# A change to a kernel

A Trainium2 kernel in raw Bass. Each change is traced through the code before it is run; then its result is given, and at the end why.

## The inputs

From the reference program:

~~~python
D_MODEL = 1024
BATCH = 1
SEQ = 256
DEPTH = 2
N_HEADS_A = 8
HEAD_DIM_A = 64
D_A = N_HEADS_A * HEAD_DIM_A
ATTN_PATTERNS = ((128, 1), (512, 4), (2048, 16))
ATTN_BLOCK = 128
NUM_BUCKETS = 32
MAX_DISTANCE = 2048
N_HEADS_M = 4
HEAD_DIM_M = 128
D_M = N_HEADS_M * HEAD_DIM_M
CONV_K = 4
MLSTM_CHUNK = 128
P_IN = 3 * D_A + 2 * D_M
D_FF = 2816
N_EXPERTS = 8
TOP_K = 2
D_FF_E = 3584
N_DENSE = (DEPTH + 1) // 2
N_MOE = DEPTH // 2
ALPHA = (2.0 * DEPTH) ** 0.25
BETA = (8.0 * DEPTH) ** -0.25
LN_EPS = 1e-5
CONV_CH = D_MODEL // 4
CONV_WIDTH = 31
MOBA_HEADS = 4
MOBA_HEAD_DIM = D_MODEL // 16
MOBA_WIDTH = MOBA_HEADS * MOBA_HEAD_DIM
MOBA_BLOCK = 256
MOBA_TOPK = 3
MOBA_Q_CHUNK = 64
GLA_HEADS = 4
GLA_WIDTH = D_MODEL // 2
GLA_DV = GLA_WIDTH // GLA_HEADS
GLA_DK = GLA_DV // 2
GLA_GATE_RANK = 16
GLA_TAU = 16.0
GLA_CHUNK = 32
MIX_WIDTH = CONV_CH + MOBA_WIDTH + GLA_WIDTH
FFN_CONV_WIDTH = 3
NORM_EPS = 1e-6
NEG_INF = -1e30
COL_A = 2 * CONV_CH
COL_B = 3 * MOBA_WIDTH
def setup_inputs(seed=0):
    out = dict(first_inputs(seed))
    for name, value in second_inputs(seed + 1).items():
        if name != "x":
            out[name + "_2"] = value
    return out
def setup_inputs(seed=0):
    import zlib
    import numpy as np
    out = dict(_drawn_inputs(seed))
    spreads = {}
    factors = {'b_gate': 8.0,
     'conv_b': 2.947,
     'm_norm_g': 6.485,
     'router_b': 7.921,
     'conv_b_2': 2.705,
     'conv_ln_b_2': 6.216,
     'gla_gate_b_2': 2.734,
     'ffn_conv_b_2': 3.057}
    for name, (base, spread) in spreads.items():
        noise = np.random.default_rng([zlib.crc32(name.encode()), seed]).standard_normal(out[name].shape)
        drawn = base * np.exp(spread * noise) if base else spread * noise
        out[name] = __import__('jax').numpy.asarray(drawn.astype(out[name].dtype))
    for name, factor in factors.items():
        out[name] = (out[name] * factor).astype(out[name].dtype)
    return out
~~~

## The kernel

This version passes the check below. Parts that the changes do not touch are left out, as marked.

~~~python
from contextlib import ExitStack
import numpy as np
import concourse.bass as bass
from concourse import mybir
ALU = mybir.AluOpType
ACT = mybir.ActivationFunctionType
F32 = mybir.dt.float32
F32R = mybir.dt.float32r
BF16 = mybir.dt.bfloat16
I32 = mybir.dt.int32
AX_X = mybir.AxisListType.X
P = 128
TT = 2
S = TT * P
D = 1024
KC = D // P
HALF = 512
NEG = -1e30
ALPHA = 4.0 ** 0.25
# ... lines 20 to 23 left out
HM, HDM = 4, 128
# ... lines 25 to 28 left out
E_N, D_FF_E = 8, 3584
# ... lines 30 to 33 left out
GCH = 32
# ... lines 35 to 44 left out
MOE_STEPS = D_FF_E // HALF
# ... lines 46 to 50 left out
MOE_UNIT0 = LAYER1_UNITS + MIX1_UNITS
# ... lines 52 to 62 stand in the diff
MERGE_UNITS = tuple((kind, c) for kind, n in (("ga", 4), ("gm", 4), ("a", 2), ("m", 2)) for c in range(n))
# ... lines 64 to 75 left out
OUT2_ROWS = (2, 3, 1, 0)
# ... lines 77 to 83 stand in the diff
BUCKET_W = 384
def constants():
    parts = {}
    def put(name, value):
        parts[name] = np.ascontiguousarray(np.broadcast_to(value, (P, np.shape(value)[-1] if np.ndim(value) else P)),
                                           dtype=np.float32)
# ... lines 90 to 100 left out
    put("causal", np.where(dist >= 0, 0.0, NEG))
    put("glamask", (p // GCH == j // GCH) & (p <= j))
# ... lines 103 to 108 stand in the diff
    exact = BUCKETS // 2
    log_b = exact + (np.log(np.maximum(u, exact).astype(np.float32) / exact) / np.log(2048 / exact)
# ... lines 111 to 116 left out
class Count:
    def __init__(self, const, terms=()):
        self.const, self.terms = const, tuple(terms)
    def __add__(self, n):
        if isinstance(n, Count):
            return Count(self.const + n.const, self.terms + n.terms)
        return Count(self.const + n, self.terms)
    def __mul__(self, n):
        return Count(self.const * n, [(r, k * n) for r, k in self.terms])
    def loop(self, register, step):
        if isinstance(register, int):
            return Count(self.const + register * step, self.terms)
        return Count(self.const, self.terms + ((register, step),))
    def value(self, scale=1, plus=0):
        out = self.const * scale + plus
        for register, k in self.terms:
            out = register * (k * scale) + out
        return out
    def turns(self, ring):
        assert all(k % ring == 0 for _, k in self.terms)
        return Count(self.const // ring, [(r, k // ring) for r, k in self.terms])
# ... lines 138 to 145 left out
def spread(ap, axis, n):
    ap = ap.unsqueeze(axis)
    shape = list(ap.shape)
    shape[axis] = n
    return ap.to_broadcast(shape)
def build(nc, A, out):
    ctx = ExitStack()
    with ctx:
# ... lines 154 to 160 stand in the diff
        w_lo = sb("w_lo", [P, SPL, UW], F32R)
        x = sb("x", [P, TT, D])
# ... lines 163 to 174 left out
        stat = sb("stat", [P, 256])
# ... lines 176 to 181 left out
        K = {}
        def const_tile(name, group, scope=None):
# ... lines 184 to 190 left out
        ident, ones = K["ident"], K["ones"]
        with ExitStack() as b1:
# ... lines 193 to 240 left out
            with ExitStack() as s:
# ... lines 242 to 244 left out
                hT_lo = sb("hT_lo", [P, 2, 2, S], F32R, scope=s)
# ... lines 246 to 263 stand in the diff
            with ExitStack() as s:
# ... lines 265 to 306 left out
        ps = ctx.enter_context(nc.psum_tensor("ps", [P, 8, HALF], F32))
# ... lines 308 to 312 left out
        def bank(b, *shape):
            n = int(np.prod(shape))
            v = ps[:, b:b + -(-n // HALF), :].rearrange("p b n -> p (b n)")[:, 0:n]
            if len(shape) == 2:
                v = v.rearrange("p (a b) -> p a b", a=shape[0])
            if len(shape) == 3:
                v = v.rearrange("p (a b c) -> p a b c", a=shape[0], b=shape[1])
            return v
# ... lines 321 to 323 left out
        def _(sp):
            def load(u, src, width):
                slot = u.const % RAW
                sp.wait_ge(S_.lo_ready, u.value(plus=1))
                dst = raw[:, slot, 0:width].rearrange("p (k n) -> p k n", k=src.shape[1])
                sp.dma_start(dst, src).then_inc(raw_landed[slot], 16)
            def columns(w, c0, n):
                return w.rearrange("(k p) n -> p k n", p=P)[:, :, c0:c0 + n]
            def feed_forward(u, w13, w2, steps):
# ... lines 333 to 341 left out
                pairs = (steps - 1) // 2
# ... lines 343 to 359 left out
            def expert_step(item, e, before, j):
                _, at = moe_step(item, j)
                for i in range(2):
                    load(at + i, expert_up(e, j, 0, i), UW)
                for i in range(2):
# ... lines 365 to 370 stand in the diff
                    for j in range(EARLY, MOE_STEPS):
                        expert_step(item, e, e, j)
# ... lines 373 to 378 stand in the diff
            sp.dma_start(onehot_sb[:], A["onehot"]).then_inc(S_.table_loaded, 16)
            sp.dma_start(relrow[:], A["rel_bias"]).then_inc(S_.table_loaded, 16)
            sp.dma_start(x[:], A["x"][0].rearrange("(t p) d -> p t d", p=P)).then_inc(S_.x_loaded, 16)
            for L in range(2):
                u = Count(0).loop(L, LAYER1_UNITS)
                w_in, w_gate = A["w_in"][L], A["w_gate"][L]
                for n, c in enumerate(IN1_COLS):
# ... lines 386 to 392 left out
                    if (L, n) == (0, 3):
                        sp.dma_start(cst_init[:], A["const3"]).then_inc(S_.start_loaded, 16)
                        sp.dma_start(cst1[:], A["const1"]).then_inc(S_.start_loaded, 16)
# ... lines 396 to 411 left out
            sp.wait_ge(S_.extra_ready, 1)
            extra = sp.value_load(extra_sb[0:1, 0:1], min_val=0, max_val=1)
            with sp.If(extra == 1):
# ... lines 415 to 420 stand in the diff
            for i in range(2):
                load(block2_units(extra) + (i - 2), expert_down(E_N - 1, MOE_STEPS - 1, i), UW)
# ... lines 423 to 430 left out
            for h in range(2):
                sp.wait_ge(S_.result_ready, h + 1)
                sp.dma_start(out[0].rearrange("(t p) d -> p t d", p=P)[:, :, h * HALF:(h + 1) * HALF],
                             xn[:, :, h * HALF:(h + 1) * HALF]).then_inc(S_.result_stored, 16)
            sp.wait_ge(S_.result_stored, 32)
        @block.gpsimd
        def _(pool):
# ... lines 438 to 443 left out
            pool.dma_start(bias_rows.rearrange("(h n) -> h n", h=HA), bvec[:]).then_inc(S_.rows_stored, 16)
            pool.wait_ge(S_.rows_stored, 16)
            for L in range(2):
# ... lines 447 to 464 left out
                    pool.wait_ge(S_.conv1_done, 1)
# ... lines 466 to 471 stand in the diff
                    for l in range(2):
# ... lines 473 to 475 left out
                if L:
                    pool.dma_start(x_rows.rearrange("(t p) d -> p t d", p=P), x[:]).then_inc(S_.rows_stored, 16)
                pool.dma_start(norm_gb[:, 0, :], over(A["ln_g"][L, 1], D)).then_inc(S_.norm_loaded, 16)
                pool.dma_start(norm_gb[:, 1, :], over(A["ln_b"][L, 1], D)).then_inc(S_.norm_loaded, 16)
# ... lines 480 to 483 left out
            extra = pool.value_load(extra_sb[0:1, 0:1], min_val=0, max_val=1)
# ... lines 485 to 492 stand in the diff
                pool.wait_ge(S_.xn_ready, L * 4 + 12)
# ... lines 494 to 521 left out
            pool.dma_start(norm_gb[:, 0, :], over(A["final_g_2"], D)).then_inc(S_.norm2_loaded, 16)
        @block.tensor
        def _(pe):
# ... lines 525 to 589 left out
            def feed_forward(u, steps, count, hh, hl, sig, xT):
# ... lines 591 to 615 left out
                pairs = (steps - 1) // 2
# ... lines 617 to 659 left out
            def mixer1(L, u):
# ... lines 661 to 703 left out
                def scores(tile, h, b, col):
                    rows = slice(64 * (h % 2), 64 * (h % 2) + 64)
# ... lines 706 to 843 left out
            def router():
                for k in range(KC):
                    if k % 2 == 0:
                        pe.wait_ge(S_.xT_lo_ready, 12 + (9 + k // 2))
# ... lines 848 to 859 stand in the diff
                for t in range(TT):
                    m = pe.matmul(ps[:, 7, 0:8], ones, chosen[:, t], start=t == 0, stop=t == TT - 1)
                m.then_inc(S_.slots_psum, 1)
            def experts():
# ... lines 864 to 871 left out
                def token_sums(item):
                    pe.wait_ge(S_.pick_ready, item.value(plus=1))
                    for t in range(TT):
                        m = pe.matmul(ps[:, 0, 0:1], pick[:, t, :], K["token"][:, t:t + 1], start=t == 0, stop=t == TT - 1)
                    m.then_inc(S_.token_psum, 1)
# ... lines 877 to 882 left out
                def up(at, b, tokens=None):
                    for i in range(2):
                        w = unit_parts(at + i, 4, HALF)
                        if tokens is not None:
                            pe.wait_ge(S_.xg_lo_ready, tokens.value(2, 1 + i))
# ... lines 888 to 896 left out
                def down_half(w, i, h, first, last, buf=0):
                    hT = [v[:, buf].rearrange("p c n -> p (c n)") for v in (hT_hi, hT_lo)]
                    for c in range(2):
                        m = product(ps[:, 4 + h, :], [v[:, (2 * i + c) * P:(2 * i + c + 1) * P] for v in hT],
                                    [v[:, c, h * HALF:(h + 1) * HALF] for v in w], first and (i, c) == (0, 0), last and (i, c) == (1, 1))
                    return m
# ... lines 903 to 911 left out
                def last_down(at, n):
                    pe.wait_ge(S_.heT_lo_ready, n.value(plus=1))
                    w = [unit_parts(at, 2, D)]
# ... lines 915 to 921 stand in the diff
                    pe.wait_ge(S_.silue_ready, n.value(plus=1))
                    up(at, 6, item if j == 0 else None)
                    hidden_T(n + -1)
                    up(at + 2, 2)
# ... lines 926 to 987 stand in the diff
# ... lines 988 to 1014 left out
                def within_chunks():
                    pe.wait_ge(S_.qkg_ready, L + 1)
# ... lines 1017 to 1029 stand in the diff
                    for n in range(NCH - 1):
                        rows = slice(GCH * (n % 4), GCH * (n % 4) + GCH)
                        for c in range(2):
                            for half in range(2):
# ... lines 1034 to 1040 stand in the diff
                        rows = slice(64 * (h % 2), 64 * (h % 2) + 64)
                        m = pe.matmul(ps[:, banks[h % 2], (h // 2) * n:(h // 2) * n + n], qbT[rows, h // 2, tile * P:(tile + 1) * P],
                                      kbT[rows, h // 2, 0:n], start=True, stop=True)
                    m.then_inc(S_.scores2, 1)
                def gla_out(heads):
                    for h in heads:
                        rows = slice(64 * (h % 2), 64 * (h % 2) + 64)
# ... lines 1048 to 1146 left out
            extra = pe.value_load(extra_sb[0:1, 0:1], min_val=0, max_val=1)
# ... lines 1148 to 1152 left out
        def _(act):
# ... lines 1154 to 1158 left out
            def used(u):
                act.wait_ge(S_.unit_used, u.value(plus=SPL + 1))
# ... lines 1161 to 1199 left out
            def feed_forward(u, steps, count, hh, sig, gated, lead):
                def step(j, at, odd, dyn, first=False, led=False):
                    if not first:
                        if not led:
                            split(at + 1)
                        split(at + 2)
                    gated(at, odd, dyn, [at + (2 if first else 3)] + ([at + 3] if first and lead else []))
                    act.wait_ge(sig["h_ready"], dyn.value(plus=3))
                    act.activation(hh[:, odd], sig["h"][:, odd].rearrange("p (c n) -> p c n", c=2), ACT.Copy)\
                       .then_inc(sig["h_hi_ready"], 1)
                step(0, u, 0, count, True)
                pairs = (steps - 1) // 2
# ... lines 1212 to 1235 left out
            def mixer1(L, u):
# ... lines 1237 to 1291 left out
                act.activation(stat[:, 24:32], ps[:, 2, 8:16], ACT.Exp, scale=-1.0).then_inc(S_.am_ready, 1)
# ... lines 1293 to 1309 left out
                def pT_pair(pair):
                    for h in (2 * pair, 2 * pair + 1):
# ... lines 1312 to 1314 left out
                        act.activation(pT1[:, h % 2], bank(3 + h % 2, 3, P), ACT.Copy).then_inc(S_.pT1_ready, 1)
# ... lines 1316 to 1345 left out
                for b in range(4):
                    act.wait_ge(S_.merged_ready, L * 4 + b + 1)
                    act.activation(xT_hi[:, 2 * b:2 * b + 2, :], ga[:, 2 * b:2 * b + 2, :], ACT.Copy).then_inc(S_.xT_hi_ready, 1)
# ... lines 1349 to 1354 left out
                x_parts(L * 8 + 4, 0, beta(2 * L))
# ... lines 1356 to 1364 stand in the diff
                        act.wait_ge(S_.xg_psum, item.value(2, b + 1))
                        act.activation(xg_hi[:, 4 * b:4 * b + 4, :], bank(b, 4, P), ACT.Copy).then_inc(S_.xg_hi_ready, 1)
# ... lines 1367 to 1369 left out
                def hidden_part(n, buf=0):
                    act.wait_ge(S_.heT_psum, n.value(plus=1))
# ... lines 1372 to 1378 stand in the diff
                    split(at + 2)
                    if j == 1 and follows:
                        expert_out(at + -1)
                    split(at + 3)
                    split(at + 4)
# ... lines 1384 to 1398 stand in the diff
                split(Count(MOE_UNIT0 + 4))
                for j in range(1, EARLY):
                    step(Count(0), j, False)
                act.wait_ge(S_.extra_ready, 1)
                extra = act.value_load(extra_sb[0:1, 0:1], min_val=0, max_val=1)
# ... lines 1404 to 1410 left out
                for j in range(EARLY, MOE_STEPS):
                    step(item, j, leads=False)
                n, at = moe_step(item + 1, 0)
# ... lines 1414 to 1425 stand in the diff
                x_parts(L * 8 + 16, 4, scale=gain(2 * L))
# ... lines 1427 to 1438 left out
                act.activation(cols2[:], ps[:, 7, 0:252], ACT.Copy).then_inc(S_.p2_cols_ready, 1)
                act.wait_ge(S_.g16_psum, L + 1)
                act.activation(gT[:], ps[0:16, 6, 0:S], ACT.Copy).then_inc(S_.g16_ready, 1)
# ... lines 1442 to 1459 left out
                act.activation(cumT[:], cumT[:], ACT.Exp, scale=1.0 / TAU).then_inc(S_.gexp_ready, 1)
# ... lines 1461 to 1467 stand in the diff
                m.then_inc(S_.kd_ready, 1)
# ... lines 1469 to 1482 left out
                def pT_pair(pair):
                    for h in (2 * pair, 2 * pair + 1):
# ... lines 1485 to 1487 left out
                        act.activation(pT2[:, h % 2], bank(2 + h % 2, 3, P), ACT.Copy).then_inc(S_.pT2_ready, 1)
# ... lines 1489 to 1512 left out
                act.activation(yA_hi[:, 0:2, :], cvT[:], ACT.Copy).then_inc(S_.yT2_hi_ready, 1)
# ... lines 1514 to 1518 left out
            act.activation(stat[:, 0:1], ones[:, 0:1], ACT.Copy).then_inc(S_.hi_ready, RAW)
            act.wait_ge(S_.bvec_psum, 1)
            act.activation(bvec[:], ps[0:HA, 0, 0:BUCKET_W], ACT.Copy).then_inc(S_.bvec_ready, 1)
# ... lines 1522 to 1530 left out
            extra = act.value_load(extra_sb[0:1, 0:1], min_val=0, max_val=1)
# ... lines 1532 to 1540 left out
        def _(dve):
# ... lines 1542 to 1545 left out
            def used(u):
                dve.wait_ge(S_.unit_used, u.value(plus=SPL + 1))
# ... lines 1548 to 1575 left out
            def col(a, n=1):
                return stat[:, a:a + n]
# ... lines 1578 to 1648 left out
            def feed_forward(u, steps, count, hh, hl, sig, hidden, lead):
                def step(at, odd, dyn, first=False, led=False):
                    if not first:
                        if not led:
                            split(at + 1)
                        split(at + 2)
                    hidden(at, odd, dyn, [at + (2 if first else 3)] + ([at + 3] if first and lead else []))
                    dve.wait_ge(sig["h_hi_ready"], dyn.value(plus=1))
                    dve.tensor_tensor(hl[:, odd], sig["h"][:, odd].rearrange("p (c n) -> p c n", c=2),
                                      hh[:, odd].bitcast(F32), ALU.subtract).then_inc(sig["h_lo_ready"], 1)
                step(u, 0, count, True)
                pairs = (steps - 1) // 2
# ... lines 1661 to 1687 left out
            def mixer1(L, u):
# ... lines 1689 to 1748 left out
                dve.scalar_tensor_tensor(wt0[:, :, 0:P], mu[:, :, 0:P], -1.0, spread(K["future"], 1, HM), ALU.mult, ALU.add)
                dve.scalar_tensor_tensor(wt1[:], mu[:, :, P:S], -1.0, spread(K["future"], 1, HM), ALU.mult, ALU.add)\
# ... lines 1751 to 1776 left out
                pairs = [(t, h) for t in range(TT) for h in range(HM)]
# ... lines 1778 to 1816 left out
                for m_, (kind, c) in enumerate(MERGE_UNITS):
# ... lines 1818 to 1834 left out
                    if kind == "m":
                        for half in range(2):
# ... lines 1837 to 1844 left out
                            dve.tensor_tensor(ga[:, q, :], ga[:, q, :], gm[:, q, :], ALU.add).then_inc(S_.merged_ready, 1)
# ... lines 1846 to 1867 left out
            def router():
# ... lines 1869 to 1872 left out
                pairs = [cmp2[:, i].rearrange("p t (e j) -> p t e j", e=E_N) for i in range(2)]
                dve.tensor_tensor(pairs[0], other, own, ALU.is_gt)
                dve.tensor_tensor(pairs[1], other, own, ALU.is_equal)
# ... lines 1876 to 1888 stand in the diff
                dve.tensor_tensor(rt[:, 3], rt[:, 1], bank(5, TT, E_N), ALU.mult)
# ... lines 1890 to 1893 left out
                    m = dve.tensor_scalar(pick[:, t, :], K["iota"], slot_of[:, t, 0:1], None, ALU.is_equal)
# ... lines 1895 to 1898 left out
                dve.tensor_scalar(extra_sb[:], stat[0:1, 102:103], float(P), 1.0, ALU.is_gt, ALU.mult).then_inc(S_.extra_ready, 1)
                dve.tensor_scalar(slot_of[:, :, E_N:2 * E_N], slot_of[:, :, 0:E_N], float(P), None, ALU.subtract)
                dve.memset(slot_of[:, :, 2 * E_N:], -1.0)
                dve.memset(gate_of[:, :, 2 * E_N:], 0.0)
# ... lines 1903 to 1909 stand in the diff
                dve.drain()
                dve.reciprocal(col(100, 2), col(100, 2))
                dve.drain()
                dve.tensor_tensor(rt[:, 0], rt[:, 0], spread(col(100, 2), 2, E_N), ALU.mult)
# ... lines 1914 to 1921 stand in the diff
                    for t in range(TT):
                        m = dve.tensor_scalar(pick[:, t, :], K["iota"], slot_of[:, t, bass.ds(at, 1)], None, ALU.is_equal)
                    m.then_inc(S_.pick_ready, 1)
                def tokens(item):
                    for b in range(2):
                        dve.wait_ge(S_.xg_hi_ready, item.value(2, b + 1))
                        dve.tensor_tensor(xg_lo[:, 4 * b:4 * b + 4, :], bank(b, 4, P), xg_hi[:, 4 * b:4 * b + 4, :].bitcast(F32),
                                          ALU.subtract).then_inc(S_.xg_lo_ready, 1)
# ... lines 1930 to 1932 left out
                def hidden_part(n, buf=0):
# ... lines 1934 to 1948 stand in the diff
                        split(at + 1)
                    if j == MOE_STEPS - 1 and leads:
# ... lines 1951 to 1974 stand in the diff
                    split(Count(MOE_UNIT0 + n))
                dve.wait_ge(S_.silue_ready, 2)
# ... lines 1977 to 1982 stand in the diff
                    for j in range(EARLY, MOE_STEPS):
                        step(item, j)
# ... lines 1985 to 1987 left out
                for j in range(EARLY, MOE_STEPS):
                    step(item, j, leads=False)
                n, at = moe_step(item + 1, 0)
# ... lines 1991 to 2002 stand in the diff
                    half_stats(t, h)
            def mixer2(L, u):
# ... lines 2005 to 2047 left out
                dve.tensor_tensor(w16_lo[:], w16[:], w16_hi[:].bitcast(F32), ALU.subtract).then_inc(S_.w16_split, 1)
# ... lines 2049 to 2080 left out
                dve.drain()
# ... lines 2082 to 2088 stand in the diff
                ahead(5)
# ... lines 2090 to 2096 stand in the diff
                        if n == 0:
                            m = dve.tensor_copy(st8[:, 1, c, :], step)
# ... lines 2099 to 2123 left out
                dve.scalar_tensor_tensor(col(96, 8), var, RMS_EPS, col(104, 8), ALU.add, ALU.add).then_inc(S_.sqrt2_in, 1)
# ... lines 2125 to 2143 left out
                dve.tensor_tensor(cvT[:], cvT[:], conv_part[:], ALU.add).then_inc(S_.conv_ready, 1)
# ... lines 2145 to 2152 left out
                dve.tensor_scalar(col(112, 8), col(112, 8), RMS_EPS, None, ALU.add).then_inc(S_.sqrt2_in, 1)
# ... lines 2154 to 2170 left out
                dve.tensor_scalar(agT[:, 0, :], ps[:, 7, S:2 * S], 1.0 / S, LN_EPS, ALU.mult, ALU.add).then_inc(S_.sqrt2_in, 1)
# ... lines 2172 to 2234 left out
            extra = dve.value_load(extra_sb[0:1, 0:1], min_val=0, max_val=1)
# ... lines 2236 to 2261 left out
    A = {name: nc.dram_tensor(f"in_{name}", a.shape, mybir.dt.from_np(a.dtype), kind="ExternalInput").ap()
         for name, a in arrays.items()}
# ... lines 2264 to 2267 left out
~~~

## The check

Each version is built for the chip and then run in the instruction-level simulator with its race detector on. The run must end, and the outputs must be finite and agree with the reference within bounds. A version can fail by a data race, a semaphore race, a deadlock, NaN or inf, wrong values, a read of memory that it has not written, or a refusal by the build. The simulator fills memory that was never written with NaN and refuses most reads of bytes that still belong to an earlier tile. The race detector takes semaphore waits and drains, with what follows from them, as order. Queue order serves between TensorE's matmuls and transposes, except in the row-tile case below; on another engine it does not order a compute instruction's write after an earlier compute instruction's read, whatever the distance. It also counts as data races, when nothing orders them, two engines on one PSUM bank and 32-partition quadrant, reads included; two matmuls from different row tiles of one tiling mode into one bank and quadrant; and two Pool instructions in which different Q7 cores both read or both write the same 16 partitions, the cores being counted from each operand's start partition. A wait on an engine's compute instruction covers its earlier compute instructions. Most reads of SBUF or PSUM bytes last written under another tensor's name are refused, padding included.

## Change 1, to the kernel above

~~~diff
--- before.py
+++ after.py
@@ -52,11 +52,9 @@
 BLOCK2_UNIT0 = 2 * MIX1_UNITS + STEP * DENSE_STEPS + E_N * EXPERT_UNITS
 assert LAYER1_UNITS % RAW == 0 and LAYER2_UNITS % RAW == 0 and EXPERT_UNITS % RAW == 0
 EARLY = 5
-PUT_STEP, DISPATCH_STEP = 4, 5
-SCATTERED = {1: (0,), 2: (1, 2), 3: (3,)}
+STORE_STEP, PICK_STEP = 2, 5
 QUARTERS = ((0, 0), (0, 1), (1, 0), (1, 1))
 NORM_ORDER = ((0, 0), (1, 0), (0, 1), (1, 1))
-QUARTER_BANKS = (0, 1, 3, 0)
 def moe_step(item, j):
     n = item * MOE_STEPS + j
     return n, n * EXPERT_STEP + (MOE_UNIT0 - 2)
@@ -77,7 +75,7 @@
 OUT2_BANKS = (1, 2, 5, 6)
 GATE_COL = 2304
 CONST = {"ident": P, "ones": P}
-CONST1 = {"before": P, "future": P, "iota": P, "lower": E_N * E_N, "token": TT}
+CONST1 = {"before": P, "future": P, "iota": P, "lower": E_N * E_N, "token": TT, "outrow": 2 * E_N}
 CONST2 = {"glamask": P, "reset": S, "causal": S}
 CONST_INIT = {"winmask": S, "flip": P}
 GROUPS = (CONST, CONST1, CONST2, CONST_INIT)
@@ -103,6 +101,7 @@
     put("reset", np.broadcast_to((np.arange(S) % GCH != 0), (P, S)))
     put("iota", np.broadcast_to(j, (P, P)))
     put("token", p + P * np.arange(TT)[None, :])
+    put("outrow", S + P * np.arange(2 * E_N))
     e = np.arange(E_N)
     put("lower", np.broadcast_to((e[None, :] < e[:, None]).reshape(1, -1), (P, E_N * E_N)))
     u = np.maximum(S - 1 - np.arange(BUCKET_W), 0)
@@ -154,7 +153,8 @@
         def sb(name, shape, dt=F32, scope=None):
             return (scope or ctx).enter_context(nc.sbuf_tensor(name, shape, dt))
         S_ = Signals(nc, ctx)
-        x_rows = nc.dram_tensor("x_rows", (S, D), F32, kind="Internal").ap()
+        rows = nc.dram_tensor("rows", (S + 2 * E_N * P, D), F32, kind="Internal").ap()
+        x_rows, out_rows = rows[0:S], rows[S:].rearrange("(i p) d -> i p d", p=P)
         bias_rows = nc.dram_tensor("bias_rows", (HA * BUCKET_W,), F32, kind="Internal").ap()
         raw = sb("raw", [P, RAW, UW])
         w_hi = sb("w_hi", [P, SPL, UW], F32R)
@@ -246,18 +246,21 @@
                 slot_of = sb("slot_of", [P, TT, 2 * E_N + 1], scope=s)
                 gate_of = sb("gate_of", [P, TT, 2 * E_N + 1], scope=s)
                 pick = sb("pick", [P, TT, P], scope=s)
-                put = sb("put", [P, TT, P], F32R, scope=s)
+                put = sb("put", [P, TT, P], scope=s)
                 xg_hi = sb("xg_hi", [P, KC, P], F32R, scope=s)
                 xg_lo = sb("xg_lo", [P, KC, P], F32R, scope=s)
-                eo_hi = sb("eo_hi", [P, D], F32R, scope=s)
-                eo_lo = sb("eo_lo", [P, D], F32R, scope=s)
+                eo = sb("eo", [P, D], scope=s)
+                er = sb("er", [P, D], scope=s)
                 y_sum = sb("y_sum", [P, TT, D], scope=s)
                 xr = sb("xr", [P, D], scope=s)
                 token_of = sb("token_of", [P, 1], I32, scope=s)
+                share = sb("share", [P, 2, TT], scope=s)
+                which = sb("which", [P, 2, TT], I32, scope=s)
                 lg8 = sb("lg8", [E_N, S], scope=s)
                 lg = sb("lg", [P, TT, E_N], scope=s)
                 cmp2 = sb("cmp2", [P, 2, TT, E_N * E_N], scope=s)
                 rt = sb("rt", [P, 6, TT, E_N], scope=s)
+                valid, vals, same = [cmp2[:, 0, :, 2 * E_N * i:2 * E_N * (i + 1)] for i in range(3)]
         with ExitStack() as b2:
             cst2 = const_tile("cst2", CONST2, b2)
             cols2 = sb("cols2", [P, 252], scope=b2)
@@ -365,6 +368,9 @@
                     load(at + (2 + i), expert_up(e, j, 1, i), UW)
                 for i in range(2):
                     load(at + (4 + i), expert_down(before, (j - 1) % MOE_STEPS, i), UW)
+            def store_out(item, rows_of):
+                sp.wait_ge(S_.eo_ready, item.value(plus=2))
+                sp.dma_start(rows_of, eo[:]).then_inc(S_.eo_stored, 16)
             def expert_pass(item0):
                 with sp.Fori(0, E_N - 1) as e:
                     item = Count(item0).loop(e, 1)
@@ -373,6 +379,8 @@
                     expert_step(item + 1, e + 1, e, 0)
                     for j in range(1, EARLY):
                         expert_step(item + 1, e + 1, e + 1, j)
+                        if j == STORE_STEP:
+                            store_out(item, out_rows[item0:item0 + E_N][e])
                 for j in range(EARLY, MOE_STEPS):
                     expert_step(Count(item0 + E_N - 1), E_N - 1, E_N - 1, j)
             sp.dma_start(cst[:], A["const0"]).then_inc(S_.ident_loaded, 16)
@@ -415,6 +423,8 @@
                 expert_step(Count(E_N), 0, E_N - 1, 0)
                 for j in range(1, EARLY):
                     expert_step(Count(E_N), 0, 0, j)
+                    if j == STORE_STEP:
+                        store_out(Count(E_N - 1), out_rows[E_N - 1])
                 expert_pass(E_N)
             with sp.Else():
                 sp.nop()
@@ -466,6 +476,9 @@
                 pool.dma_start(norm_gb[:, 0, :], over(A["ln_g"][L, 0], D)).then_inc(S_.norm_loaded, 16)
                 pool.dma_start(norm_gb[:, 1, :], over(A["ln_b"][L, 0], D)).then_inc(S_.norm_loaded, 16)
                 if L == 0:
+                    for at in range(S + (E_N - 1) * P, S + 2 * E_N * P, S):
+                        n = min(S, S + 2 * E_N * P - at)
+                        pool.dma_start(rows[at:at + n], A["x"][0, 0:n]).then_inc(S_.rows_stored, 16)
                     column = lambda dst, v: pool.dma_start(dst, v.rearrange("(c p) -> p c", p=P), allow_slow_non_contiguous=True)                        .then_inc(S_.beta_loaded, 16)
                     for n, v in enumerate((A["ln_b"][0, 0], A["ln_b"][0, 1], A["ln_b"][1, 0])):
                         column(beta(n), v)
@@ -485,8 +498,30 @@
             with pool.Fori(0, extra * E_N + (E_N - 1)) as e:
                 pool.wait_ge(S_.token_ready, Count(0).loop(e, 1).value(plus=1))
                 pool.sem_inc(S_.gather_begun, 1)
-                pool.wait_ge(S_.rows_stored, 32)
+                pool.wait_ge(S_.rows_stored, 112)
                 pool.indirect_dma_start(xr[:], None, x_rows, bass.IndirectOffsetOnAxis(token_of[:], 0)).then_inc(S_.rows_gathered, 16)
+            pool.tensor_scalar(y_sum[:], x[:], ALPHA, None, ALU.mult)
+            pool.wait_ge(S_.eo_stored, Count(E_N - 1).loop(extra, E_N).value(16))
+            pool.sem_inc(S_.gather_begun, 1)
+            pool.wait_ge(S_.which_ready, 1)
+            pairs = [(t, i) for t in range(TT) for i in range(2)]
+            into = [(xr, er)[i] for _, i in pairs]
+            landed = (S_.xr_gathered, S_.er_gathered)
+            def gather(q):
+                t, i = pairs[q]
+                pool.indirect_dma_start(into[q][:], None, rows, bass.IndirectOffsetOnAxis(which[:, i, t:t + 1], 0))\
+                    .then_inc(landed[i], 16)
+            gather(0)
+            gather(1)
+            for q, (t, i) in enumerate(pairs):
+                pool.wait_ge(landed[i], 16 * (t + 1))
+                pool.tensor_scalar(into[q][:], into[q][:], share[:, i, t:t + 1], None, ALU.mult)
+                pool.drain()
+                m = pool.tensor_tensor(y_sum[:, t, :], y_sum[:, t, :], into[q][:], ALU.add)
+                pool.drain()
+                if q < 2:
+                    gather(q + 2)
+            m.then_inc(S_.y_ready, 1)
             pool.wait_ge(S_.xn_ready, 10)
             pool.dma_start(cst2[:], A["const2"]).then_inc(S_.norm2_loaded, 16)
             for L in range(2):
@@ -848,12 +883,12 @@
                     m = product(ps[0:E_N, 4, 0:S], [v[:, k, :] for v in (rw_hi, rw_lo)], [v[:, k, :] for v in (xT_hi, xT_lo)],
                                 k == 0, k == KC - 1)
                 m.then_inc(S_.logits_psum, 1)
-                pe.wait_ge(S_.lg8_ready, 1)
+                pe.wait_ge(S_.router_acted, 1)
                 for t in range(TT):
                     m = pe.transpose(ps[:, 6, E_N * t:E_N * (t + 1)], lg8[:, t * P:(t + 1) * P], ident[0:E_N, 0:E_N])
                 m.then_inc(S_.logits_psum, 1)
                 busy_while_norm(3, 24)
-                pe.wait_ge(S_.chosen_ready, 1)
+                pe.wait_ge(S_.ranked, 2)
                 chosen = rt[:, 1]
                 pe.matmul(ps[:, 5, 0:16], K["before"], chosen.rearrange("p t e -> p (t e)"), start=True, stop=False)
                 pe.matmul(ps[:, 5, 8:16], ones, chosen[:, 0], start=False, stop=True).then_inc(S_.slots_psum, 1)
@@ -915,7 +950,7 @@
                     down_half(w[0], 0, 0, False, True, 1)
                     down_half(w[0], 0, 1, False, True, 1).then_inc(S_.unit_used, 1)
                     w.append(unit_parts(at + 1, 2, D))
-                    down_half(w[1], 1, 0, False, True, 1).then_inc(S_.eo_psum, 1)
+                    down_half(w[1], 1, 0, False, True, 1).then_inc(S_.last_psum, 1)
                     down_half(w[1], 1, 1, False, True, 1).then_inc(S_.unit_used, 1)
                 def step(item, j, ends=False, leads=False):
                     n, at = moe_step(item, j)
@@ -926,62 +961,48 @@
                     if leads:
                         rows_T(item + 1)
                     if j == 1:
-                        pe.wait_ge(S_.eo_lo_ready, item.value(plus=1))
+                        pe.wait_ge(S_.eo_ready, item.value(plus=1))
                     down(at + 4, n + -1, first=j == 1, last=j == 0, between=(lambda: hidden_T(n)) if ends else None)
                 def put_T(item):
-                    pe.wait_ge(S_.put_ready, item.value(plus=1))
                     for t in range(TT):
                         m = pe.transpose(ps[:, 3, t * P:(t + 1) * P], pick[:, t, :], ident)
-                    m.then_inc(S_.put_psum, 1)
+                    m.then_inc(S_.last_psum, 1)
                 def scatter(quarter, b):
                     t, h = quarter
-                    pe.matmul(ps[:, b, :], put[:, t, :], eo_hi[:, h * HALF:(h + 1) * HALF], start=True, stop=False)
-                    pe.matmul(ps[:, b, :], put[:, t, :], eo_lo[:, h * HALF:(h + 1) * HALF], start=False, stop=True)\
+                    pe.matmul(ps[:, b, :], put[:, t, :], eo[:, h * HALF:(h + 1) * HALF], start=True, stop=True)\
                       .then_inc(S_.y_psum, 1)
-                def early(item):
-                    for j in range(1, EARLY):
-                        step(item + 1, j)
-                        for q in SCATTERED.get(j, ()):
-                            if q == 0:
-                                pe.wait_ge(S_.put_ready, item.value(plus=2))
-                                pe.wait_ge(S_.eo_lo_ready, item.value(plus=2))
-                                pe.wait_ge(S_.y_added, item.value(4, 1))
-                            if q == 3:
-                                pe.wait_ge(S_.y_added, item.value(4, 2))
-                            scatter(QUARTERS[q], QUARTER_BANKS[q])
-                        if j == PUT_STEP:
-                            put_T(item + 1)
                 def late(item, last):
                     for j in range(EARLY, MOE_STEPS):
                         ends = j == MOE_STEPS - 1
                         step(item, j, last and ends, ends and not last)
-                        if j == DISPATCH_STEP and not last:
-                            pe.wait_ge(S_.y_added, item.value(4, 1))
-                            token_sums(item + 1)
+                        if j == PICK_STEP:
+                            if last:
+                                put_T(item)
+                            else:
+                                token_sums(item + 1)
                 dispatch(Count(0))
                 pe.wait_ge(S_.silue_ready, 1)
                 up(Count(MOE_UNIT0), 6, Count(0))
                 up(Count(MOE_UNIT0 + 2), 2)
                 for j in range(1, EARLY):
                     step(Count(0), j)
-                    if j == PUT_STEP:
-                        put_T(Count(0))
                 pe.wait_ge(S_.extra_ready, 1)
                 extra = pe.value_load(extra_sb[0:1, 0:1], min_val=0, max_val=1)
                 with pe.Fori(0, extra * E_N + (E_N - 1)) as e:
                     item = Count(0).loop(e, 1)
                     late(item, False)
-                    step(item + 1, 0)
-                    early(item)
+                    for j in range(EARLY):
+                        step(item + 1, j)
                 item = Count(E_N - 1).loop(extra, E_N)
                 late(item, True)
                 n, at = moe_step(item + 1, 0)
                 last_down(at, n + -1)
-                pe.wait_ge(S_.put_ready, item.value(plus=2))
-                pe.wait_ge(S_.y_added, item.value(4, 1))
+                pe.wait_ge(S_.last_ready, 1)
                 for q in range(4):
-                    if q % 2 == 0:
-                        pe.wait_ge(S_.eo_lo_ready, item.value(plus=2 + q // 2))
+                    if q == 0:
+                        pe.wait_ge(S_.half_ready, 1)
+                    if q == 2:
+                        pe.wait_ge(S_.last_ready, 2)
                     scatter(NORM_ORDER[q], q)
             def mixer2(L, u):
                 busy_while_norm(6, 10 if L else 120)
@@ -1017,13 +1038,13 @@
                     for t in range(TT):
                         for c in range(2):
                             m = pe.transpose(ps[:, 2, (2 * t + c) * P:(2 * t + c + 1) * P], kdT[:, c, t * P:(t + 1) * P], ident)
-                    m.then_inc(S_.kd_psum, 1)
+                    m.then_inc(S_.memory2_psum, 1)
                     for h in range(GH):
                         rows = slice(64 * (h % 2), 64 * (h % 2) + 64)
                         for t in range(TT):
                             m = pe.matmul(bank(3 + h % 2, 2, TT, P)[:, h // 2, t, :], kgT[rows, h // 2, t * P:(t + 1) * P],
                                           qgT[rows, h // 2, t * P:(t + 1) * P], start=True, stop=True)
-                    m.then_inc(S_.at_psum, 1)
+                    m.then_inc(S_.memory2_psum, 1)
                 def state_steps():
                     pe.wait_ge(S_.kd_ready, L + 1)
                     pe.wait_ge(S_.at_ready, L + 1)
@@ -1034,7 +1055,7 @@
                                 h = 2 * c + half
                                 m = pe.matmul(bank(4 + n % 4, 2, 2, GDV)[:, n // 4, c, :], kdz[rows, 2 * (n // 4) + c, half, :],
                                               vc[rows, n // 4, h * GDV:(h + 1) * GDV], start=half == 0, stop=half == 1)
-                    m.then_inc(S_.ds_psum, 1)
+                    m.then_inc(S_.memory2_psum, 1)
                 def scores(tile, banks):
                     n = P * (tile + 1)
                     for h in range(HB):
@@ -1356,9 +1377,9 @@
             def router():
                 split(Count(MOE_UNIT0 + 2))
                 act.wait_ge(S_.logits_psum, 1)
-                act.activation(lg8[:], ps[0:E_N, 4, 0:S], ACT.Copy).then_inc(S_.lg8_ready, 1)
-                act.wait_ge(S_.rexp_in, 1)
-                act.activation(rt[:, 0], rt[:, 0], ACT.Exp).then_inc(S_.rexp_out, 1)
+                act.activation(lg8[:], ps[0:E_N, 4, 0:S], ACT.Copy).then_inc(S_.router_acted, 1)
+                act.wait_ge(S_.ranked, 1)
+                act.activation(rt[:, 0], rt[:, 0], ACT.Exp).then_inc(S_.router_acted, 1)
             def experts():
                 def tokens(item):
                     for b in range(2):
@@ -1372,7 +1393,7 @@
                     act.activation(hT_hi[:, buf], ps[:, 7, :].rearrange("p (c n) -> p c n", c=2), ACT.Copy).then_inc(S_.heT_hi_ready, 1)
                 def expert_out(last_unit):
                     used(last_unit)
-                    act.activation(eo_hi[:], bank(4, D), ACT.Copy).then_inc(S_.eo_hi_ready, 1)
+                    act.activation(eo[:], bank(4, D), ACT.Copy).then_inc(S_.eo_ready, 1)
                 def step(item, j, follows=True, leads=True):
                     n, at = moe_step(item, j)
                     split(at + 1)
@@ -1384,15 +1405,18 @@
                     hidden_part(n + -1)
                     silu(at)
                     split(at + 5)
-                    if j == PUT_STEP + 1:
-                        act.wait_ge(S_.put_psum, item.value(plus=1))
-                        act.activation(put[:], bank(3, TT, P), ACT.Copy).then_inc(S_.put_ready, 1)
-                    if j == MOE_STEPS - 1 and leads:
-                        used(at + 3)
-                        tokens(item + 1)
+                    if j == EARLY - 1 and follows:
+                        act.wait_ge(S_.eo_stored, item.value(16))
+                    if j == MOE_STEPS - 1:
+                        if leads:
+                            used(at + 3)
+                            tokens(item + 1)
+                        else:
+                            act.wait_ge(S_.last_psum, 1)
+                            act.activation(put[:], bank(3, TT, P), ACT.Copy).then_inc(S_.last_ready, 1)
                     split(at + 6)
                 act.activation(stat[:, 5:6], ones[:, 0:1], ACT.Copy).then_inc(S_.silue_ready, 1)
-                act.activation(stat[:, 7:8], ones[:, 0:1], ACT.Copy).then_inc(S_.put_ready, 1)
+                act.activation(stat[:, 7:8], ones[:, 0:1], ACT.Copy).then_inc(S_.eo_ready, 1)
                 tokens(Count(0))
                 split(Count(MOE_UNIT0 + 3))
                 silu(Count(MOE_UNIT0))
@@ -1414,12 +1438,8 @@
                 hidden_part(n + -1, 1)
                 split(at + 1)
                 split(at + 2)
-                for h in range(2):
-                    if h == 0:
-                        act.wait_ge(S_.eo_psum, 1)
-                    else:
-                        used(at + 1)
-                    act.activation(eo_hi[:, h * HALF:(h + 1) * HALF], ps[:, 4 + h, :], ACT.Copy).then_inc(S_.eo_hi_ready, 1)
+                used(at + 1)
+                act.activation(eo[:, HALF:], ps[:, 5, :], ACT.Copy).then_inc(S_.last_ready, 1)
                 split(at + 3)
             def mixer2(L, u):
                 square_roots(8 * L, QUARTERS if L else NORM_ORDER)
@@ -1461,7 +1481,7 @@
                 ahead(5)
                 out(5, vc[:, :, 256:512], bank(1, TT, 256))
                 act.wait_ge(S_.zeroed2, L + 1)
-                act.wait_ge(S_.kd_psum, L + 1)
+                act.wait_ge(S_.memory2_psum, L * 3 + 1)
                 for half in range(2):
                     cols = slice(64 * half, 64 * half + 64)
                     m = act.activation(kdz[:, :, half, cols], bank(2, 4, P)[:, :, cols], ACT.Copy)
@@ -1876,13 +1896,13 @@
                 dve.reduce_max(col(100, 2), lg[:], AX_X)
                 dve.drain()
                 dve.tensor_tensor(cmp2[:, 1], cmp2[:, 1], spread(K["lower"], 1, TT), ALU.mult)
-                dve.tensor_tensor(rt[:, 0], lg[:], spread(col(100, 2), 2, E_N), ALU.subtract).then_inc(S_.rexp_in, 1)
+                dve.tensor_tensor(rt[:, 0], lg[:], spread(col(100, 2), 2, E_N), ALU.subtract).then_inc(S_.ranked, 1)
                 dve.drain()
                 dve.tensor_tensor(cmp2[:, 0], cmp2[:, 0], cmp2[:, 1], ALU.add)
                 dve.drain()
                 dve.reduce_sum(rt[:, 2], pairs[0], AX_X)
                 dve.drain()
-                dve.tensor_scalar(rt[:, 1], rt[:, 2], 2.0, None, ALU.is_lt).then_inc(S_.chosen_ready, 1)
+                dve.tensor_scalar(rt[:, 1], rt[:, 2], 2.0, None, ALU.is_lt).then_inc(S_.ranked, 1)
                 dve.drain()
                 dve.tensor_scalar(rt[:, 4], rt[:, 1], 4.0 * S, -4.0 * S, ALU.mult, ALU.add)
                 dve.wait_ge(S_.slots_psum, 1)
@@ -1903,7 +1923,7 @@
                 dve.drain()
                 split(Count(MOE_UNIT0 + 2))
             def gates():
-                dve.wait_ge(S_.rexp_out, 1)
+                dve.wait_ge(S_.router_acted, 2)
                 dve.tensor_tensor(rt[:, 0], rt[:, 0], rt[:, 1], ALU.mult)
                 dve.drain()
                 dve.reduce_sum(col(100, 2), rt[:, 0], AX_X)
@@ -1914,8 +1934,36 @@
                 dve.drain()
                 for b in range(2):
                     dve.tensor_copy(gate_of[:, :, b * E_N:(b + 1) * E_N], rt[:, 0])
-                dve.tensor_scalar(y_sum[:], x[:], ALPHA, None, ALU.mult).then_inc(S_.y_added, 1)
-                dve.drain()
+                dve.drain()
+            def places():
+                slots = slot_of[:, :, 0:2 * E_N]
+                dve.tensor_scalar(valid, slots, 0.0, None, ALU.is_ge)
+                dve.tensor_scalar(same, slots, float(P), None, ALU.is_lt)
+                dve.tensor_scalar(col(103), col(102), float(P), None, ALU.is_gt)
+                dve.drain()
+                dve.tensor_tensor(valid, valid, same, ALU.mult)
+                dve.tensor_tensor(vals, slots, spread(K["outrow"], 1, TT), ALU.add)
+                dve.drain()
+                dve.memset(valid[:, :, 2 * E_N - 1:], 0.0)
+                dve.tensor_scalar(valid[:, :, E_N - 1:E_N], valid[:, :, E_N - 1:E_N], col(103), None, ALU.mult)
+                dve.drain()
+                dve.tensor_tensor(vals, vals, valid, ALU.mult)
+                dve.tensor_tensor(valid, valid, gate_of[:, :, 0:2 * E_N], ALU.mult)
+                dve.drain()
+                dve.reduce_max(col(104, 2), vals, AX_X)
+                dve.reduce_sum(col(106, 2), vals, AX_X)
+                dve.drain()
+                dve.tensor_tensor(col(106, 2), col(106, 2), col(104, 2), ALU.subtract)
+                dve.drain()
+                for i in range(2):
+                    dve.tensor_tensor(same, vals, spread(col(104 + 2 * i, 2), 2, 2 * E_N), ALU.is_equal)
+                    dve.tensor_copy(which[:, i, :], col(104 + 2 * i, 2))
+                    dve.drain()
+                    dve.tensor_tensor(same, same, valid, ALU.mult)
+                    dve.drain()
+                    m = dve.reduce_sum(share[:, i, :], same, AX_X)
+                    dve.drain()
+                m.then_inc(S_.which_ready, 1)
             def experts():
                 def tokens_of(item):
                     at = item.value()
@@ -1934,15 +1982,6 @@
                     dve.wait_ge(S_.heT_hi_ready, n.value(plus=1))
                     dve.tensor_tensor(hT_lo[:, buf], ps[:, 7, :].rearrange("p (c n) -> p c n", c=2), hT_hi[:, buf].bitcast(F32),
                                       ALU.subtract).then_inc(S_.heT_lo_ready, 1)
-                def expert_out(item):
-                    dve.wait_ge(S_.eo_hi_ready, item.value(plus=1))
-                    dve.tensor_tensor(eo_lo[:], bank(4, D), eo_hi[:].bitcast(F32), ALU.subtract).then_inc(S_.eo_lo_ready, 1)
-                def add(item, q):
-                    dve.wait_ge(S_.y_psum, item.value(4, q + 1))
-                    t, h = QUARTERS[q]
-                    y = y_sum[:, t, h * HALF:(h + 1) * HALF]
-                    dve.scalar_tensor_tensor(y, ps[:, QUARTER_BANKS[q], :], gate_of[:, t, bass.ds(item.value(), 1)], y,
-                                             ALU.mult, ALU.add).then_inc(S_.y_added, 1)
                 def step(item, j, follows=True, leads=True):
                     n, at = moe_step(item, j)
                     if j != 1 or follows:
@@ -1951,24 +1990,17 @@
                         dve.wait_ge(S_.token_psum, item.value(plus=1))
                         dve.tensor_copy(token_of[:], ps[:, 0, 0:1]).then_inc(S_.token_ready, 1)
                     split(at + 2)
-                    if j == 1 and follows:
-                        expert_out(item + -1)
                     split(at + 3)
                     split(at + 4)
                     hidden_part(n + -1)
                     split(at + 5)
-                    if follows:
-                        for q in SCATTERED.get(j - 1, ()):
-                            add(item + -1, q)
                     dve.wait_ge(S_.silue_ready, n.value(plus=2))
                     hidden(at)
-                    if j == PUT_STEP + 1 and leads:
-                        dve.wait_ge(S_.put_psum, item.value(plus=1))
+                    if j == PICK_STEP and leads:
                         tokens_of(item + 1)
                     if j == MOE_STEPS - 1 and leads:
                         tokens(item + 1)
                     split(at + 6)
-                dve.memset(stat[:, 6:7], 0.0).then_inc(S_.eo_lo_ready, 1)
                 tokens(Count(0))
                 gates()
                 for n in range(3, 6):
@@ -1977,6 +2009,8 @@
                 hidden(Count(MOE_UNIT0))
                 for j in range(1, EARLY):
                     step(Count(0), j, False)
+                    if j == 1:
+                        places()
                 extra = dve.value_load(extra_sb[0:1, 0:1], min_val=0, max_val=1)
                 with dve.Fori(0, extra * E_N + (E_N - 1)) as e:
                     item = Count(0).loop(e, 1)
@@ -1991,12 +2025,11 @@
                 hidden_part(n + -1, 1)
                 split(at + 1)
                 split(at + 2)
-                for h in range(2):
-                    dve.wait_ge(S_.eo_hi_ready, item.value(plus=1 + h))
-                    q = slice(h * HALF, (h + 1) * HALF)
-                    dve.tensor_tensor(eo_lo[:, q], ps[:, 4 + h, :], eo_hi[:, q].bitcast(F32), ALU.subtract).then_inc(S_.eo_lo_ready, 1)
+                dve.wait_ge(S_.last_psum, 2)
+                dve.tensor_copy(eo[:, 0:HALF], ps[:, 4, :]).then_inc(S_.half_ready, 1)
+                dve.wait_ge(S_.y_ready, 1)
                 for q, (t, h) in enumerate(NORM_ORDER):
-                    dve.wait_ge(S_.y_psum, item.value(4, q + 1))
+                    dve.wait_ge(S_.y_psum, q + 1)
                     dve.scalar_tensor_tensor(quarter(t, h), ps[:, q, :], gate_of[:, t, bass.ds(item.value(), 1)],
                                              y_sum[:, t, h * HALF:(h + 1) * HALF], ALU.mult, ALU.add)
                     dve.drain()
@@ -2082,7 +2115,7 @@
                 for j in range(4):
                     dve.tensor_copy(qgm[:].rearrange("p c t j n -> p (c t) j n")[:, :, j, GCH * j:GCH * (j + 1)],
                                     qcT[:].rearrange("p c (t n) -> p (c t) n", t=TT)[:, :, GCH * j:GCH * (j + 1)])
-                dve.wait_ge(S_.at_psum, L + 1)
+                dve.wait_ge(S_.memory2_psum, L * 3 + 2)
                 for q in range(2):
                     m = dve.tensor_tensor(atT[:, q::2], bank(3 + q, 2, TT, P), spread(spread(K["glamask"], 1, TT), 1, 2), ALU.mult)
                 m.then_inc(S_.at_ready, 1)
@@ -2090,7 +2123,7 @@
                 convolve(2)
                 ahead(6)
                 convolve(1)
-                dve.wait_ge(S_.ds_psum, L + 1)
+                dve.wait_ge(S_.memory2_psum, L * 3 + 3)
                 for n in range(NCH - 1):
                     for c in range(2):
                         step = bank(4 + n % 4, 2, 2, GDV)[:, n // 4, c, :]
~~~

### Trace

1. The hunks, in order.
 - Constants: PUT_STEP, DISPATCH_STEP, SCATTERED and QUARTER_BANKS go. STORE_STEP=2 and PICK_STEP=5 come, and const1 gains `outrow` (16 columns).
 - DRAM: `rows` has 256+2048 rows, split into `x_rows` and `out_rows`.
 - SBUF: `put` becomes F32. `eo` and `er` replace eo_hi and eo_lo. `share` and `which` are new, and `valid, vals, same` are views of cmp2[:,0].
 - SP: `store_out` on eo_ready and eo_stored.
 - Pool: five fill DMAs, rows_stored 112, then gathers into xr and er and a sum into y_sum (xr_gathered, er_gathered, y_ready).
 - PE: semaphores merged into router_acted, ranked, last_psum and memory2_psum. Scatter remains only for the last item, in banks 0-3.
 - ACT: eo copies, eo_stored wait, put copy, last_ready.
 - DVE: new `places()`, per-item adds removed, half_ready and y_ready in the tail, memory2_psum counts.

2. Fill count. `range(S + (E_N - 1) * P, S + 2 * E_N * P, S)` gives 1152, 1408, 1664, 1920, 2176, with n = 256 four times and then 128. That is 80 increments. bias_rows adds 16 and x_rows 16, so the total is 112 and equals the wait. The earlier `wait_ge(S_.rows_stored, 16)` precedes the fills. Rows 256..1151 are items 0..6, which are always stored. Every gatherable row is written.

3. Stores of eo. ACT's initial increment makes eo_ready 1. step(item, 1) writes item-1 and brings it to item+1. `store_out(item)` waits item+2, which is the write of that item. PE at j == 1 waits item+1 before overwriting banks 4-5, which is the copy out of them. For item 0 the initial 1 serves. ACT at j == 4 waits eo_stored >= 16*item, so items 0..item-1 have landed in full before the next expert_out. With e=0 SP stores item 0, with e=6 item 6, and item 7 in the extra branch through `out_rows[E_N - 1]`. The second pass stores 8..14. The last total is (7+8*extra)*16, as Pool waits. Each DMA on eo_stored follows the previous one's ACT wait, so no two are in flight together. SP waits at j=2 after all step-1 loads are issued, so expert_out's inputs are already on the way and no cycle appears.

4. Could Pool's gather(0) overwrite xr while PE still transposes it for the last item? rows_T(item) is issued at j=6 of item-1. The chain unit_used, expert_out, eo_ready, store, eo_stored then reaches Pool's wait, so PE's read is covered. For q=0,1 the buffer is scaled, drained, added, drained, and only then refilled by gather(q+2). y_sum's first write is followed by the drain after the first scaling before it is read. All Pool operands start at partition 0 and lie in SBUF. This part holds.

5. Tail. PE put_T increments last_psum to 1, and last_down's half 0 makes it 2. ACT copies put (last_ready 1), and DVE copies eo's first half after last_psum 2 (half_ready). ACT copies the second half after used(at+1) (last_ready 2). PE q=0,1 take h=0 under half_ready, and q=2,3 take h=1 under last_ready 2. DVE's eo write follows the last store through ACT's j == 4 wait, then heT_hi_ready and PE. Both matmul operands are F32, so types agree. Banks 0-3 are written once each. put_T uses bank 3 and ACT reads it before last_ready 1.

6. Merged semaphores. router_acted is incremented only by ACT (1, 2), ranked only by DVE (1, 2), memory2_psum only by PE, three per layer: L*3+1, +2, +3 in the order transposes, scores, state steps. Each has one incrementing engine, so no count can be met by a different engine.

7. Values in `places()`. An unchosen slot is near -1024, so valid is 0. A chosen slot below 128 gives row 256+128i+slot. Item 15 is zeroed, and item 7 is multiplied by count > 128, so the last item is excluded in both cases. The maximum and sum minus maximum give the two rows. A missing second gives row 0, where `same` picks only entries with valid 0, hence share 0 on finite data. Rows stay below 2304, exact in fp32. The arithmetic is right.

8. Ordering in `places()`, line by line on one VectorE queue. The first three writes are drained. `valid = valid*same` and `vals = slots+outrow` are disjoint and drained. The memset at column 15 and the scaling of column 7 are disjoint and drained. Next stand, adjacent:
 `dve.tensor_tensor(vals, vals, valid, ALU.mult)`
 `dve.tensor_tensor(valid, valid, gate_of[:, :, 0:2 * E_N], ALU.mult)`
 The first reads all of `valid`, the second writes all of `valid`, and no drain or wait stands between. Is this write after read ordered? The check says that queue order on an engine other than TensorE does not order a write after an earlier read, whatever the distance. The drain comes only after both. The bytes are identical: cmp2[:, 0, :, 0:16], all partitions. The chip's per-op flush does not alter the detector's stated rule, since only waits and drains count.

9. Is there an escape? The first instruction has no semaphore and the second no wait, so nothing orders them indirectly. The code runs unconditionally, after step(Count(0), 1), on every input.

10. The rest of `places()`. reduce_max and reduce_sum only read vals, and drains follow. In the loop, `same` is written, drained, multiplied, drained, reduced into share, drained; the next trip's write of `same` follows that drain. The two `which` copies read columns 104 and 106, which are not rewritten there. Only the pair in step 8 is bare.

11. Forecast. Counts, stores, gathers, tail and values close. The single fault is the unordered overwrite of `valid` right after its read by the preceding VectorE instruction. It is present on every schedule and would be reported as a data race before the gathers run. The unseen uses of stat columns 103-107 are left aside.

Verdict before the run: it fails with a data race (chance of passing: 12 in 100).

### Result

The version passed the check. It also gave the right result on a Trainium2 chip.

## Why change 1 passed

A near version failed with a data race:

~~~text
PsumBankConflict: PSUM bank conflict (core 0): Activation READ(ps) and the earlier DVE READ(ps) both use PSUM bank 4, partitions 0-31, and nothing orders them: the earlier instruction is DVE instruction #959 and engine Activation is only synchronized with DVE instructions through #957.
Prior Instruction I-12713 : DVE TensorCopy wait:S[last_psum]>=2 out=[dt.float32@eo_set+256:[[1024, 128], [1, 256]]] in=[dt.float32@ps_set+2304:[[4096, 128], [1, 256]]]  update:S[last_lo_ready]++1
[cut]
~~~

From that version to this one:

~~~diff
--- before.py
+++ after.py
@@ -1000,7 +1000,8 @@
                 pe.wait_ge(S_.last_ready, 1)
                 for q in range(4):
-                    if q % 2 == 0:
-                        pe.wait_ge(S_.last_ready, 2 + q // 2)
-                        pe.wait_ge(S_.last_lo_ready, 1 + q // 2)
+                    if q == 0:
+                        pe.wait_ge(S_.half_ready, 1)
+                    if q == 2:
+                        pe.wait_ge(S_.last_ready, 2)
                     scatter(NORM_ORDER[q], q)
             def mixer2(L, u):
@@ -1438,11 +1439,6 @@
                 split(at + 1)
                 split(at + 2)
-                for h in range(2):
-                    if h == 0:
-                        act.wait_ge(S_.last_psum, 2)
-                    else:
-                        used(at + 1)
-                    q = slice(h * HALF, h * HALF + 256)
-                    act.activation(eo[:, q], ps[:, 4 + h, 0:256], ACT.Copy).then_inc(S_.last_ready, 1)
+                used(at + 1)
+                act.activation(eo[:, HALF:], ps[:, 5, :], ACT.Copy).then_inc(S_.last_ready, 1)
                 split(at + 3)
             def mixer2(L, u):
@@ -2030,11 +2026,6 @@
                 split(at + 1)
                 split(at + 2)
-                for h in range(2):
-                    if h == 0:
-                        dve.wait_ge(S_.last_psum, 2)
-                    else:
-                        used(at + 1)
-                    q = slice(h * HALF + 256, (h + 1) * HALF)
-                    dve.tensor_copy(eo[:, q], ps[:, 4 + h, 256:]).then_inc(S_.last_lo_ready, 1)
+                dve.wait_ge(S_.last_psum, 2)
+                dve.tensor_copy(eo[:, 0:HALF], ps[:, 4, :]).then_inc(S_.half_ready, 1)
                 dve.wait_ge(S_.y_ready, 1)
                 for q, (t, h) in enumerate(NORM_ORDER):
~~~

The place that could most easily have broken is the last item's copy out of banks 4 and 5, which DVE and ACT share. `dve.tensor_copy(eo[:, 0:HALF], ps[:, 4, :])` touches only bank 4 and `act.activation(eo[:, HALF:], ps[:, 5, :], ACT.Copy)` only bank 5, so the two may overlap.

In the near version both engines read bank 4, columns 0 to 255 on ACT and 256 to 511 on DVE, after the same `last_psum` wait. The message names that pair: DVE's TensorCopy at `ps_set+2304` is bank 4 (2048) plus 256. Disjoint columns do not help. The deciding rule is in the check and the message, and the Trainium skill's PSUM page agrees: ScalarE and VectorE reads of one bank and quadrant collide on the chip. PE's later half-1 write goes to bank 5, which ACT reads only after `used(at + 1)`.

The pair blamed in the forecast was not reported. No message shows why. In both instructions `valid` has the same pattern, and the second also reads it. On the chip, the VectorE page describes a flush that starts after the last input is consumed, though an instruction that is not held may start earlier. The second write trails the first read along identical patterns, which likely suffices; the chip run was right.

The trace in hindsight. Step 8 went wrong. It took `dve.tensor_tensor(vals, vals, valid, ALU.mult)` followed by `dve.tensor_tensor(valid, valid, gate_of[:, :, 0:2 * E_N], ALU.mult)` as an almost certain report, from the check's sentence on queue order. The pass contradicts that reading for this pair, and no run shows which feature exempts it. The printed code did show that the two use `valid` with identical access patterns and that the second reads it too; step 8 noted the identical bytes only as grounds for a race and did not mention the second's read. Step 9's facts are true, since no semaphore, wait or drain stands between the two; step 11 went wrong in concluding from them that the pair "would be reported as a data race".

Step 5 was right about counts but never asked whether DVE's and ACT's concurrent copies share a bank. `ps[:, 4, :]` against `ps[:, 5, :]` answers that at once, and it was the real risk. Its "Banks 0-3 are written once each" holds for the scatters alone, since `put_T` writes bank 3 first.

To carry over. When a copy out of PSUM is divided between VectorE and ScalarE, divide it by bank, not by columns of one bank, unless a wait orders the two reads. A bare overwrite after a read on VectorE, with identical patterns and in place, was accepted here, so it deserves a doubtful forecast and not a near-certain one.
